# A change to a kernel

A Trainium2 kernel in Tile for eight cores. Each change is traced through the code before it is run; then its result is given, and at the end why.

## The inputs

From the reference program:

~~~python
D_MODEL = 2048
BATCH = 1
SEQ = 256
DEPTH = 1
N_MIXERS = 2
EPS = 1e-6
ML_HEADS = 8
ML_DQK = 128
ML_DV = 256
ML_CHUNK = 64
GATE_CAP = 15.0
SW_HEADS = 32
SW_KV_HEADS = 4
SW_HEAD_DIM = 64
SW_WINDOW = 128
SW_BLOCK = 128
D_FF = 5632
CONV_WIDTH = 3
kernel_name = "hybrid_mlstm_swa_convffn_adaln"
_drawn_inputs = setup_float32
def setup_float32(seed: int = 0) -> dict:
    key = jax.random.key(0)
    ks = jax.random.split(key, 24)
    D, F = D_MODEL, D_FF
    H = ML_HEADS
    ml_in = 2 * H * ML_DQK + 2 * H * ML_DV + 2 * H
    sw_in = (SW_HEADS + 2 * SW_KV_HEADS) * SW_HEAD_DIM
    def nrm(k, shape, scale):
        return jax.random.normal(k, shape, jnp.float32) * scale
    f_bias = jnp.linspace(3.0, 6.0, H, dtype=jnp.float32)
    gate_bias = jnp.concatenate([nrm(ks[4], (H,), 0.1), f_bias + nrm(ks[5], (H,), 0.1)])
    return {
        "x": nrm(ks[0], (BATCH, SEQ, D), 1.0),
        "c": nrm(ks[1], (BATCH, D), 1.0),
        "l0_w_mod": nrm(ks[2], (D, 6 * D), 0.5 * D ** -0.5),
        "l0_b_mod": nrm(ks[3], (6 * D,), 0.01),
        "l0_w_in": nrm(ks[6], (D, ml_in), D ** -0.5),
        "l0_gate_bias": gate_bias,
        "l0_h_norm": 1.0 + nrm(ks[7], (H * ML_DV,), 0.02),
        "l0_w_out": nrm(ks[8], (H * ML_DV, D), (H * ML_DV) ** -0.5),
        "l0_w_up": nrm(ks[9], (D, 2 * F), D ** -0.5),
        "l0_conv_w": nrm(ks[10], (CONV_WIDTH, 2 * F), CONV_WIDTH ** -0.5),
        "l0_conv_b": nrm(ks[11], (2 * F,), 0.01),
        "l0_w_down": nrm(ks[12], (F, D), F ** -0.5),
        "l1_w_mod": nrm(ks[13], (D, 6 * D), 0.5 * D ** -0.5),
        "l1_b_mod": nrm(ks[14], (6 * D,), 0.01),
        "l1_w_qkv": nrm(ks[15], (D, sw_in), D ** -0.5),
        "l1_q_norm": 1.0 + nrm(ks[16], (SW_HEAD_DIM,), 0.02),
        "l1_k_norm": 1.0 + nrm(ks[17], (SW_HEAD_DIM,), 0.02),
        "l1_sinks": nrm(ks[18], (SW_HEADS,), 1.0),
        "l1_w_out": nrm(ks[19], (SW_HEADS * SW_HEAD_DIM, D), (SW_HEADS * SW_HEAD_DIM) ** -0.5),
        "l1_w_up": nrm(ks[20], (D, 2 * F), D ** -0.5),
        "l1_conv_w": nrm(ks[21], (CONV_WIDTH, 2 * F), CONV_WIDTH ** -0.5),
        "l1_conv_b": nrm(ks[22], (2 * F,), 0.01),
        "l1_w_down": nrm(ks[23], (F, D), F ** -0.5),
    }
def setup_float32(seed=0):
    import zlib
    import numpy as np
    out = dict(_drawn_inputs(seed))
    spreads = {}
    factors = {'l0_b_mod': 4.938, 'l0_h_norm': 78.974, 'l0_conv_b': 87.613}
    for name, (base, spread) in spreads.items():
        noise = np.random.default_rng([zlib.crc32(name.encode()), seed]).standard_normal(out[name].shape)
        drawn = base * np.exp(spread * noise) if base else spread * noise
        out[name] = __import__('jax').numpy.asarray(drawn.astype(out[name].dtype))
    for name, factor in factors.items():
        out[name] = (out[name] * factor).astype(out[name].dtype)
    return out
def setup_inputs():
    return {k: jnp.asarray(v).astype(jnp.bfloat16) for k, v in setup_float32(0).items()}
~~~

## The kernel

This version passes the check below.

~~~python
import concourse.bass as bass
import concourse.tile as tile
from concourse import mybir
from concourse.libnrt import PhysicalAddress, get_dma_mask_from_physical, logical_to_physical_core_id
from concourse.masks import make_identity
BF = mybir.dt.bfloat16
F32 = mybir.dt.float32
ACT = mybir.ActivationFunctionType
ALU = mybir.AluOpType
D = 2048
S = 256
NH = 8
DK = 128
DV = 256
FF = 5632
FC = FF // 8
KT = D // 128
EPS = 1e-6
CAP = 15.0
GROUPS = [list(range(8))]
def input_shard_spec():
    return {}
def kernel(tc, ins, outs):
    nc = tc.nc
    with nc.allow_non_contiguous_dma(reason="per-core column slices"), nc.allow_low_precision(
        reason="bf16 operands"
    ):
        _body(tc, nc, ins, outs[0])
def _body(tc, nc, ins, out):
    x_d = ins["x"]
    w_mod = ins["l0_w_mod"]
    w_in = ins["l0_w_in"]
    w_out = ins["l0_w_out"]
    w_up = ins["l0_w_up"]
    w_down = ins["l0_w_down"]
    pe, act, dve, pool, sp = nc.tensor, nc.scalar, nc.vector, nc.gpsimd, nc.sync
    ET = mybir.EngineType
    with (
        tc.sbuf_pool(name="per", bufs=1) as per,
        tc.sbuf_pool(name="wk", bufs=2) as wk,
        tc.sbuf_pool(name="wmp", bufs=3) as wmp,
        tc.psum_pool(name="pm", bufs=5) as pm,
        tc.psum_pool(name="pt", bufs=3) as pt,
        tc.manual_schedule(engines={ET.PE, ET.Activation, ET.DVE, ET.Pool, ET.SP}),
    ):
        def P(shape, dt, name):
            return per.tile(shape, dt, name=name)
        ev0 = P([128, 8, 4], F32, "ev0")
        ev1 = [P([128, 8, 2, 128], BF, f"ev1_{h}") for h in range(2)]
        UC = [128, 129]
        NU = [2 * c + 2 for c in UC]
        ev2 = [P([128, 8, NU[h]], BF, f"ev2_{h}") for h in range(2)]
        PIECES = [(0, 0, 256), (1, 0, 192), (1, 192, 64)]
        ev3 = [P([128, 8, n], BF, f"ev3_{i}") for i, (_, _, n) in enumerate(PIECES)]
        ev4 = [P([128, 8, 256], BF, f"ev4_{t}") for t in range(2)]
        qkx = P([128, 3, S], BF, "qkx")
        shared = [ev0, qkx, *ev1, *ev2, *ev3, *ev4]
        history = []
        last = [4]
        def load(dst, src, depth=4):
            depth = last[0] = max(depth, last[0] - 1)
            i = sp.dma_start(out=dst, in_=src)
            if len(history) >= depth:
                tc.add_manual_dep(i.ins, history[-depth], mybir.DependencyInfo(
                    mybir.DependencyClass.Sync, mybir.DependencyReason.DATA), reason="bounded load queue")
            history.append(i.ins.name)
        c16 = P([16, 128], BF, "c16")
        act.dma_start(out=c16[:], in_=ins["c"][0, :].rearrange("(k p) -> k p", p=128))
        xr = per.tile([128, 2, D], BF, name="xr", tag="big8")
        def load_x(t):
            for h in range(2):
                load(xr[:, t, h * 1024:(h + 1) * 1024], x_d[0, t * 128:(t + 1) * 128, h * 1024:(h + 1) * 1024])
        load_x(0)
        load_x(1)
        pid = nc.partition_id(engines=[ET.SP, ET.Pool, ET.DVE])
        act.preload_act_table_set("natural_log_exp_and_others")
        wmod_v = w_mod.rearrange("(k p) (s n) -> p k s n", p=128, s=6)
        def load_mod(seg, step=4, depth=None):
            w = wmp.tile([128, KT, 256], BF, name=f"wm{seg}", tag="wm")
            k = 0
            while k < KT:
                n = KT - k if KT - k == 4 else step
                load(w[:, k:k + n, :], wmod_v[:, k:k + n, seg, bass.ds(pid * 256, 256)], depth or {4: 4, 2: 5}[step])
                k += n
            return w
        wsc1 = load_mod(1)
        wsh1 = load_mod(0)
        idb = P([128, 128], BF, "idb")
        make_identity(nc, idb[:])
        st = P([14, 128], BF, "st")
        pool.dma_start(out=st[0:12, :], in_=ins["l0_b_mod"].rearrange("(s n) -> s n", s=6)[:, bass.ds(pid * 256, 256)]
                       .rearrange("s (j p) -> s j p", p=128))
        pool.dma_start(out=st[12:14, :], in_=ins["l0_h_norm"][bass.ds(pid * 256, 256)].rearrange("(j p) -> j p", p=128))
        gb = P([128, 2], BF, "gb")
        pool.dma_start(out=gb[:], in_=ins["l0_gate_bias"].rearrange("(a h) -> a h", h=8)[:, bass.ds(pid, 1)]
                       .rearrange("a h -> (a h)").partition_broadcast(128))
        xs = P([128, 2, 256], BF, "xs")
        for t in range(2):
            pool.tensor_copy(xs[:, t, :], xr[:, t, bass.ds(pid * 256, 256)])
        epst = P([128, 1], F32, "epst")
        dve.memset(epst[:], EPS)
        idf = P([128, 128], F32, "idf")
        make_identity(nc, idf[:])
        maskT = P([128, 128], BF, "maskT")
        dve.memset(maskT[:], 0.0)
        pool.affine_select(out=maskT[:], in_=maskT[:], compare_op=ALU.is_ge, fill=-30000.0,
                           base=0, pattern=[[1, 128]], channel_multiplier=-1)
        tri = P([128, 128], F32, "tri")
        dve.memset(tri[:], 1.0)
        pool.affine_select(out=tri[:], in_=tri[:], compare_op=ALU.is_ge, fill=0.0,
                           base=0, pattern=[[1, 128]], channel_multiplier=-1)
        zer = P([128, 512], BF, "zer")
        dve.memset(zer[:], 0.0)
        win_v = w_in.rearrange("(k p) n -> p k n", p=128)
        win = per.tile([128, KT * 784], BF, name="win", tag="win")
        wg = win[:, 0:KT * 16].rearrange("p (k n) -> p k n", k=KT)
        wqk = win[:, KT * 16:KT * 272].rearrange("p (k n) -> p k n", k=KT)
        wv = win[:, KT * 272:KT * 528].rearrange("p (k n) -> p k n", k=KT)
        wo = win[:, KT * 528:KT * 784].rearrange("p (k n) -> p k n", k=KT)
        load(wg[:], win_v[:, :, 6144:6160])
        qk0 = (pid // 2) * 256 + (pid % 2) * 1024
        for k in range(0, KT, 2):
            load(wqk[:, k:k + 2, :], win_v[:, k:k + 2, bass.ds(qk0, 256)], 7)
        for k in range(0, KT, 4):
            load(wv[:, k:k + 4, :], win_v[:, k:k + 4, bass.ds(2048 + pid * 256, 256)])
        for k in range(0, KT, 4):
            load(wo[:, k:k + 4, :], win_v[:, k:k + 4, bass.ds(4096 + pid * 256, 256)])
        wout = P([128, KT, 256], BF, "wout")
        wout_v = w_out.rearrange("(k p) n -> p k n", p=128)
        for k, n in ((0, 3), (3, 3), (6, 3), (9, 3), (12, 4)):
            load(wout[:, k:k + n, :], wout_v[:, k:k + n, bass.ds(pid * 256, 256)], 5)
        wmg1 = load_mod(2, 2)
        wsc2 = load_mod(4, 4, 9)
        wsh2 = load_mod(3, 2)
        wu = P([128, 2, KT, 512], BF, "wu")
        wuc = P([128, 2, KT, 256], BF, "wuc")
        wup_v = w_up.rearrange("(k p) (a n) -> p k a n", p=128, a=2)
        for c in range(3):
            for a in range(2):
                n = 4 if c or a else 2
                for k in range(0, KT, n):
                    dst = wu[:, a, k:k + n, c * 256:(c + 1) * 256] if c < 2 else wuc[:, a, k:k + n, :]
                    load(dst, wup_v[:, k:k + n, a, bass.ds(pid * FC + min(c * 256, FC - 256), 256)], 4 if n == 4 else 5)
        wd = per.tile([128, 6, D], BF, name="wd", tag="win")
        wmg2 = load_mod(5)
        for k in range(6):
            lo = 64 if k == 5 else 0
            for h in range(1 if lo else 2):
                w = D if lo else D // 2
                load(wd[lo:128, k, h * w:(h + 1) * w],
                     w_down[bass.ds(pid * FC + k * 128, 128 - lo), h * w:(h + 1) * w])
        v1 = P([128, 2, 256], BF, "v1")
        aT = P([128, 6, S], BF, "aT")
        onesb = P([128, 1], BF, "onesb")
        onesf = P([128, 128], F32, "onesf")
        negf = P([1, 128], BF, "negf")
        with tc.collective(replica_groups=GROUPS, shared_outs=[b[:] for b in shared], sems=14) as cc:
            sems = list(cc.sems)
            def exchange(dst, src, pattern, rearrange=False):
                sem = sems.pop(0)
                kw = dict(rearrange=pattern) if rearrange else dict(repeat=pattern)
                cc.remote_dma_broadcast_einops(dst, src, remote_sem=sem, **kw)
                cc.wait_inc(sem, 16, acquire=[dst])
            def point_to_point(target, dst, src, engines):
                sem = sems.pop(0)
                for arm in tc.SwitchCoreId([ET.Pool], n=512):
                    rank = arm.logical % 8
                    to = logical_to_physical_core_id(arm.logical - rank + target(rank), arm.node_id_4, trn_type="TRN2")
                    mask, n = 0, 0
                    for e in range(16):
                        if n < engines and get_dma_mask_from_physical(arm.pa.phys, to) >> e & 1:
                            mask, n = mask | 1 << e, n + 1
                    assert n == engines
                    pa = PhysicalAddress.from_phys(to, node_id=arm.node_id_4)
                    cc.remote_dma(dst(rank), src(rank), remote_sem=sem, pid=pa.pnc, routing_id=pa.rid, dma_engine_mask=mask)
                return sem
            pc = pt.tile([128, 16], BF, name="pc", tag="t")
            pe.transpose(pc[:], c16[:], idb[0:16, 0:16])
            ce = wk.tile([128, 16], F32, name="ce")
            act.activation(ce[:], pc[:], ACT.Exp, scale=-1.0)
            dve.tensor_scalar(ce[:], ce[:], 1.0, None, ALU.add)
            dve.reciprocal(ce[:], ce[:])
            sc = P([128, 16], BF, "sc")
            scf = P([128, 16], F32, "scf")
            dve.tensor_tensor(scf[:], ce[:], pc[:], ALU.mult)
            dve.tensor_copy(sc[:], scf[:])
            dve.memset(onesf[:], 1.0)
            dve.memset(onesb[:], 1.0)
            dve.memset(negf[:], -1.0)
            dve.memset(aT[0:64, 5, :], 0.0)
            xnT = P([128, KT, S], BF, "xnT")
            def warm(n):
                pw = pt.tile([128, 512], F32, name="pw", tag="t")
                for _ in range(n):
                    pe.matmul(pw[:], idb[:], zer[:], start=True, stop=True)
            def gemv_start(w):
                ps = [pt.tile([128, 1], F32, name="pg", tag="t") for _ in range(2)]
                for g in range(4):
                    gemv_part(ps, w, g)
                return ps
            def gemv_part(ps, w, g):
                for j in range(2):
                    for k in range(4 * g, 4 * g + 4):
                        pe.matmul(ps[j][:], w[:, k, j * 128:(j + 1) * 128], sc[:, k:k + 1], start=k == 0, stop=k == KT - 1)
            def gemv_end(ps, dst, seg):
                for j in range(2):
                    b = cols[:, seg * 2 + j:seg * 2 + j + 1]
                    if j:
                        act.activation(dst[:, j:j + 1], ps[j][:], ACT.Identity, bias=b)
                    else:
                        dve.tensor_scalar(dst[:, j:j + 1], ps[j][:], b, None, ALU.add)
            def gemv(w, dst, seg):
                gemv_end(gemv_start(w), dst, seg)
            def squares(t):
                ss = wk.tile([128, 2], F32, name="ss")
                for h in range(2):
                    junk = xnT[:, 12:16, :].rearrange("p k t -> p (k t)")
                    act.activation(junk, xr[:, t, h * 1024:(h + 1) * 1024], ACT.Square, accum_out=ss[:, h:h + 1])
                return ss
            def root(ss):
                s1 = wk.tile([128, 1], F32, name="s1")
                dve.tensor_tensor(s1[:], ss[:, 0:1], ss[:, 1:2], ALU.add)
                act.activation(s1[:], s1[:], ACT.Ln, scale=1.0 / D, bias=epst[:])
                act.activation(s1[:], s1[:], ACT.Exp, scale=-0.5)
                return s1
            def normalise(t, h, s1):
                dve.tensor_scalar(xr[:, t, h * 512:(h + 1) * 512], xr[:, t, h * 512:(h + 1) * 512], s1[:], None, ALU.mult)
            def trans(t, k):
                px = pt.tile([128, 4, 128], BF, name="px", tag="t")
                for i in range(4):
                    pe.transpose(px[:, i, :], xr[:, t, (k + i) * 128:(k + i + 1) * 128], idb[:])
                return px
            def evac_x(t, g, px, eng=dve):
                dst = xnT[:, 4 * g:4 * g + 4, t * 128:(t + 1) * 128]
                if eng is act:
                    act.activation(dst, px[:], ACT.Copy)
                else:
                    dve.tensor_copy(dst, px[:])
            cols = P([128, 14], F32, "cols")
            pst = pt.tile([128, 14], BF, name="pst", tag="t")
            warm(6)
            pe.transpose(pst[:], st[:], idb[0:14, 0:14])
            s1 = root(squares(0))
            dve.tensor_copy(cols[:], pst[:])
            dve.tensor_scalar(cols[:, 2:4], cols[:, 2:4], 1.0, None, ALU.add)
            dve.tensor_scalar(cols[:, 8:10], cols[:, 8:10], 1.0, None, ALU.add)
            ss1 = squares(1)
            for g in range(4):
                normalise(0, g, s1)
            pxs0 = []
            for g in range(4):
                pxs0.append(trans(0, 4 * g))
                if g == 2:
                    s1 = root(ss1)
                if g > 0:
                    evac_x(0, g - 1, pxs0[g - 1])
            for g in range(4):
                normalise(1, g, s1)
                if g == 0:
                    evac_x(0, 3, pxs0[3])
            mine0 = P([128, 4], F32, "mine0")
            pg0 = gemv_start(wsc1)
            pg1 = [pm.tile([128, 1], F32, name="pg", tag="m") for _ in range(2)]
            for g in range(4):
                evac_x(1, g, trans(1, 4 * g), act if g in (1, 3) else dve)
                if g == 0:
                    gemv_end(pg0, mine0[:, 2:4], 1)
                if g < 3:
                    gemv_part(pg1, wsh1, g)
            gemv_part(pg1, wsh1, 3)
            gemv_end(pg1, mine0[:, 0:2], 0)
            warm(6)
            exchange(ev0[:], mine0[:], "R p f -> S p R f")
            ccol = P([44, 128], BF, "ccol")
            pool.memset(ccol[:], 0.0)
            for j in range(4):
                src = (ins["l0_conv_w"][j] if j < 3 else ins["l0_conv_b"]).rearrange("(a f) -> a f", a=2)
                r0 = j * 11
                pool.dma_start(out=ccol[r0:r0 + 10, :], in_=src[:, bass.ds(pid * FC, 640)].rearrange("a (t p) -> a t p", p=128))
                pool.dma_start(out=ccol[r0 + 10:r0 + 11, :], in_=src[:, bass.ds(pid * FC + 640, 64)])
            hmT = xnT
            def modulate(eng, dst, src, k):
                r, j = k // 2, k % 2
                if eng is act:
                    act.activation(dst, src, ACT.Identity, scale=ev0[:, r, 2 + j:3 + j], bias=ev0[:, r, j:j + 1])
                else:
                    eng.tensor_scalar(dst, src, ev0[:, r, 2 + j:3 + j], ev0[:, r, j:j + 1], ALU.mult, ALU.add)
            pgt = [pt.tile([128, 16], F32, name=f"pgt{t}", tag="t") for t in range(2)]
            pq = [pm.tile([128, S], F32, name=f"pq{a}", tag="m") for a in range(2)]
            for k in range(KT):
                modulate(act if k % 3 == 2 else dve, hmT[:, k, :], xnT[:, k, :], k)
                for t in range(2):
                    pe.matmul(pgt[t][:], hmT[:, k, t * 128:(t + 1) * 128], wg[:, k, :], start=k == 0, stop=k == KT - 1)
                for a in range(2):
                    pe.matmul(pq[a][:], wqk[:, k, a * 128:(a + 1) * 128], hmT[:, k, :], start=k == 0, stop=k == KT - 1)
            gq = P([128, 2, 2], F32, "gq")
            for t in range(2):
                dve.tensor_tensor(gq[:, t, :], pgt[t][:].rearrange("p (a h) -> p a h", a=2)[:, :, bass.ds(pid, 1)]
                                  .rearrange("p a h -> p (a h)"), gb[:], ALU.add)
            act.activation(qkx[:, 0, :], pq[0][:], ACT.Copy, scale=DK ** -0.25)
            dve.tensor_scalar(qkx[:, 2, :], pq[1][:], DK ** -0.25, None, ALU.mult)
            swap = point_to_point(lambda rank: rank ^ 1, lambda rank: qkx[:, 1, :], lambda rank: qkx[:, 2 - 2 * (rank & 1), :], 16)
            cc.wait_inc(swap, 16, acquire=[qkx[:, 1, :]])
            pv = [pm.tile([128, 256], F32, name=f"pv{t}", tag="m") for t in range(2)]
            def v_proj(u0, u1):
                for k in range(2 * u0, 2 * u1):
                    for t in range(2):
                        pe.matmul(pv[t][:], hmT[:, k, t * 128:(t + 1) * 128], wv[:, k, :], start=k == 0, stop=k == KT - 1)
            v_proj(0, 4)
            gf = gq[:].rearrange("p t c -> p (t c)")
            ge = P([128, 4], F32, "ge")
            act.activation(ge[:], gf, ACT.Exp, scale=-2.0 / CAP)
            dve.tensor_scalar(ge[:], ge[:], 1.0, None, ALU.add)
            dve.reciprocal(ge[:], ge[:])
            gc = P([128, 2, 2], F32, "gc")
            dve.tensor_scalar(gc[:].rearrange("p t c -> p (t c)"), ge[:], 2 * CAP, -CAP, ALU.mult, ALU.add)
            ef = P([128, 2], F32, "ef")
            act.activation(ef[:], gc[:, :, 1], ACT.Exp, scale=-1.0)
            nlf = P([128, 2], F32, "nlf")
            act.activation(nlf[:], ef[:], ACT.Ln, bias=1.0)
            pcs = pt.tile([128, 2], F32, name="pcs", tag="t")
            pe.matmul(pcs[:, 0:1], tri[:], nlf[:, 0:1], start=True, stop=True)
            pe.matmul(pcs[:, 1:2], tri[:], nlf[:, 1:2], start=True, stop=False)
            pe.matmul(pcs[:, 1:2], onesf[:], nlf[:, 0:1], start=False, stop=True)
            acol = P([128, 2], F32, "acol")
            dve.tensor_tensor(acol[:], pcs[:], gc[:, :, 0], ALU.add)
            nF = P([128, 2], F32, "nF")
            dve.tensor_copy(nF[:], pcs[:])
            v_proj(4, 6)
            qT = P([128, S], BF, "qT")
            kT = P([128, S], BF, "kT")
            dve.tensor_copy(qT[:], qkx[:, bass.ds(pid % 2, 1), :].rearrange("p a t -> p (a t)"))
            dve.tensor_copy(kT[:], qkx[:, bass.ds(pid % 2 + 1, 1), :].rearrange("p a t -> p (a t)"))
            psc = pm.tile([128, 3, 128], F32, name="psc", tag="m")
            TS = ((0, 0), (1, 0), (1, 1))
            par = pt.tile([1, 256], F32, name="par", tag="t")
            for t in range(2):
                pe.transpose(par[:, t * 128:(t + 1) * 128], acol[:, t:t + 1], idf[:])
            mrow = P([1, 256], BF, "mrow")
            dve.tensor_tensor_scan(out=mrow[:], data0=zer[0:1, 0:256], data1=par[:], initial=0.0, op0=ALU.max, op1=ALU.max)
            v_proj(6, 7)
            for i, (t, s) in enumerate(TS):
                pe.matmul(psc[:, i, :], kT[:, s * 128:(s + 1) * 128], qT[:, t * 128:(t + 1) * 128], start=True, stop=True)
            v_proj(7, 8)
            for t in range(2):
                act.activation(v1[:, t, :], pv[t][:], ACT.Copy)
            dms = {}
            for t, s in TS:
                pdm = pt.tile([128, 128], F32, name="pdm", tag="t")
                if s == t:
                    pe.matmul(pdm[:], idb[:], maskT[:], start=True, stop=False)
                pe.matmul(pdm[:], negf[:], mrow[:, t * 128:(t + 1) * 128], start=s != t, stop=True)
                dm = P([128, 128], F32, f"dm{t}{s}")
                act.activation(dm[:], pdm[:], ACT.Exp, bias=acol[:, s:s + 1])
                dms[t, s] = dm
            po = [pm.tile([128, 2, 128], F32, name="po", tag="m")]
            def o_proj(t, u0, u1):
                for u in range(u0, u1):
                    j, k = u // KT, u % KT
                    pe.matmul(po[t][:, j, :], wo[:, k, j * 128:(j + 1) * 128], hmT[:, k, t * 128:(t + 1) * 128],
                              start=k == 0, stop=k == KT - 1)
            o_proj(0, 0, 8)
            pcl = pt.tile([128, 2, 2], BF, name="pcl", tag="t")
            for t in range(2):
                pe.transpose(pcl[:, t, 0:1], mrow[:, t * 128:(t + 1) * 128], idb[0:1, 0:1])
            ptl = {}
            for i, (t, s) in enumerate(TS):
                w = P([128, 128], BF, f"ptl{t}{s}")
                dve.tensor_tensor(w[:], dms[t, s][:], psc[:, i, :], ALU.mult)
                ptl[t, s] = w
            em = P([128, 2], F32, "em")
            dve.tensor_tensor(em[:], nF[:], pcl[:, :, 0], ALU.subtract)
            act.activation(em[:], em[:], ACT.Exp)
            o_proj(0, 8, 16)
            pn = [pm.tile([128, 256], F32, name=f"pn{t}", tag="m") for t in range(2)]
            pden = pt.tile([128, 2], F32, name="pden", tag="t")
            ssq = P([128, 2], F32, "ssq")
            for t in range(2):
                for s in range(t + 1):
                    pe.matmul(pden[:, t:t + 1], ptl[t, s][:], onesb[:], start=s == 0, stop=s == t)
            for t in range(2):
                for s in range(t + 1):
                    pe.matmul(pn[t][:], ptl[t, s][:], v1[:, s, :], start=s == 0, stop=s == t)
            o_proj(0, 16, 32)
            rd = P([128, 2], F32, "rd")
            dve.scalar_tensor_tensor(rd[:], pden[:], -1.0, em[:], ALU.mult, ALU.max)
            dve.tensor_tensor(rd[:], rd[:], pden[:], ALU.max)
            dve.scalar_tensor_tensor(rd[:], rd[:], EPS, rd[:], ALU.mult, ALU.mult)
            msq = P([128, 2], F32, "msq")
            def head_norm(t):
                jk = wk.tile([128, 256], BF, name="jk")
                act.activation(jk[:], pn[t][:], ACT.Square, accum_out=ssq[:, t:t + 1])
                act.activation(msq[:, t:t + 1], ssq[:, t:t + 1], ACT.Ln, scale=1.0 / DV, bias=rd[:, t:t + 1])
                act.activation(msq[:, t:t + 1], msq[:, t:t + 1], ACT.Exp, scale=-0.5)
                og = wk.tile([128, 256], BF, name="og")
                dve.tensor_scalar(og[:], pn[t][:], msq[:, t:t + 1], None, ALU.mult)
                return og
            def turn(og):
                pog = pt.tile([128, 2, 128], BF, name="pog", tag="t")
                for j in range(2):
                    pe.transpose(pog[:, j, :], og[:, j * 128:(j + 1) * 128], idb[:])
                w = wk.tile([128, 2, 128], BF, name="ogT")
                for j in range(2):
                    dve.tensor_scalar(w[:, j, :], pog[:, j, :], cols[:, 12 + j:13 + j], None, ALU.mult)
                return w
            def gate(t):
                eo = wk.tile([128, 2, 128], F32, name="eo")
                act.activation(eo[:], po[t][:], ACT.Exp, scale=-1.0)
                act.activation(eo[:], eo[:], ACT.Ln, bias=1.0)
                sg = wk.tile([128, 2, 128], BF, name="sgo")
                act.activation(sg[:], eo[:], ACT.Exp, scale=-1.0)
                return sg
            def send_o(t, ogT, sg):
                o1 = P([128, 2, 128], BF, f"o1_{t}")
                dve.tensor_tensor(o1[:], ogT[:], sg[:], ALU.mult)
                exchange(ev1[t][:], o1[:], "R p j f -> S p R j f")
            xsT = P([128, 2, S], BF, "xsT")
            pxs = pt.tile([128, 2, S], BF, name="pxs", tag="t")
            for j in range(2):
                for t in range(2):
                    pe.transpose(pxs[:, j, t * 128:(t + 1) * 128], xs[:, t, j * 128:(j + 1) * 128], idb[:])
            po.append(pm.tile([128, 2, 128], F32, name="po", tag="m"))
            og0 = head_norm(0)
            sg0 = gate(0)
            o_proj(1, 0, 6)
            ogT0 = turn(og0)
            send_o(0, ogT0, sg0)
            og1 = head_norm(1)
            dve.tensor_copy(xsT[:], pxs[:])
            o_proj(1, 6, 14)
            g1 = P([128, 2], F32, "g1")
            sc2 = P([128, 2], F32, "sc2")
            gemv(wmg1, g1[:], 2)
            ogT1 = turn(og1)
            o_proj(1, 14, 32)
            sg1 = gate(1)
            gemv(wsc2, sc2[:], 4)
            send_o(1, ogT1, sg1)
            ccols = P([128, 44], F32, "ccols")
            pcc = pt.tile([128, 44], BF, name="pcc", tag="t")
            pe.transpose(pcc[:], ccol[:], idb[0:44, 0:44])
            dve.tensor_copy(ccols[:], pcc[:])
            wsum = P([128, 11], F32, "wsum")
            dve.tensor_tensor(wsum[:], ccols[:, 0:11], ccols[:, 11:22], ALU.add)
            dve.tensor_tensor(wsum[:], wsum[:], ccols[:, 22:33], ALU.add)
            warm(2)
            def cw(tap, ft):
                return ccols[:, tap * 11 + ft:tap * 11 + ft + 1]
            x1T = [P([128, 2, 128], F32, f"x1T{t}") for t in range(2)]
            hf = [P([128, NU[t]], BF, f"hf{t}") for t in range(2)]
            x1 = [P([128, 256], F32, f"x1_{t}") for t in range(2)]
            py = []
            def w_out_proj(t, j):
                if j == 0:
                    py.append(pm.tile([128, 2, 128], F32, name="py", tag="m"))
                for k in range(KT):
                    pe.matmul(py[t][:, j, :], wout[:, k, j * 128:(j + 1) * 128], ev1[t][:, k // 2, k % 2, :],
                              start=k == 0, stop=k == KT - 1)
            def residual_sum(t):
                u = UC[t]
                sq = wk.tile([128, 2, 128], BF, name="sq")
                prs = pt.tile([128, 1], F32, name="prs", tag="t")
                for j in range(2):
                    dve.scalar_tensor_tensor(x1T[t][:, j, :], py[t][:, j, :], g1[:, j:j + 1],
                                             xsT[:, j, t * 128:(t + 1) * 128], ALU.mult, ALU.add)
                    act.activation(sq[:, j, :], x1T[t][:, j, :], ACT.Square)
                sqs[t] = (sq, prs)
            sqs = {}
            def scale_hf(t):
                u = UC[t]
                dve.tensor_scalar(hf[t][:, 0:128], x1T[t][:, 0, :], sc2[:, 0:1], None, ALU.mult)
                act.activation(hf[t][:, u:u + 128], x1T[t][:, 1, :], ACT.Copy, scale=sc2[:, 1:2])
            def send_hf(t):
                u = UC[t]
                sq, prs = sqs[t]
                for j in range(2):
                    pe.matmul(prs[:], sq[:, j, :], onesb[:], start=j == 0, stop=j == 1)
                dve.tensor_copy(hf[t][:, 2 * u:2 * u + 1], prs[:])
                dve.tensor_tensor(hf[t][:, 2 * u + 1:2 * u + 2], prs[:], hf[t][:, 2 * u:2 * u + 1], ALU.subtract)
                exchange(ev2[t][:], hf[t][:], "R p f -> S p R f")
            def residual(t):
                pxx = pt.tile([128, 256], F32, name="pxx", tag="t")
                for j in range(2):
                    pe.transpose(pxx[:, j * 128:(j + 1) * 128], x1T[t][:, j, :], idf[:])
                act.activation(x1[t][:], pxx[:], ACT.Copy)
            rb = [P([128, 128], F32, f"rb{t}") for t in range(2)]
            def rstd(t):
                u = UC[t]
                tot = wk.tile([128, 1], F32, name="tot")
                dve.reduce_sum(tot[:], ev2[t][:, :, 2 * u:2 * u + 2], axis=mybir.AxisListType.XY)
                if t == 0:
                    act.activation(tot[:], tot[:], ACT.Ln, scale=1.0 / D, bias=epst[:])
                    act.activation(tot[:], tot[:], ACT.Exp, scale=-0.5)
                    y = tot
                else:
                    I32 = mybir.dt.int32
                    v = wk.tile([128, 1], F32, name="nv")
                    dve.tensor_scalar(v[:], tot[:], 1.0 / D, EPS, ALU.mult, ALU.add)
                    y = wk.tile([128, 1], F32, name="ny")
                    sh = wk.tile([128, 1], I32, name="nsh")
                    dve.tensor_scalar(sh[:], v[:].bitcast(I32), 1, None, ALU.logical_shift_right)
                    dve.tensor_scalar(y[:].bitcast(I32), sh[:], -1, 0x5F3759DF, ALU.mult, ALU.add)
                    w = wk.tile([128, 1], F32, name="nw")
                    for _ in range(2):
                        dve.tensor_tensor(w[:], y[:], y[:], ALU.mult)
                        dve.tensor_scalar(w[:], w[:], v[:], -0.5, ALU.mult, ALU.mult)
                        dve.scalar_tensor_tensor(y[:], w[:], 1.5, y[:], ALU.add, ALU.mult)
                dg = wk.tile([128, 128], F32, name="dg")
                dve.tensor_scalar(dg[:], idf[:], y[:], None, ALU.mult)
                return dg
            def spread(t, dg):
                prb = pt.tile([128, 128], F32, name="prb", tag="t")
                pe.matmul(prb[:], onesf[:], dg[:], start=True, stop=True)
                act.activation(rb[t][:], prb[:], ACT.Copy)
            w_out_proj(0, 0)
            w_out_proj(0, 1)
            residual_sum(0)
            warm(3)
            scale_hf(0)
            send_hf(0)
            gemv(wsh2, hf[1][:, 0:258].rearrange("p (j n) -> p j n", j=2)[:, :, 128], 3)
            residual(0)
            w_out_proj(1, 0)
            w_out_proj(1, 1)
            residual_sum(1)
            scale_hf(1)
            wux = P([128, KT, 2, 64], BF, "wux")
            zz = [P([128, 2 + S], BF, f"zz{ft}") for ft in range(11)]
            bs = P([128, 11], F32, "bs")
            pus = {}
            gates = {}
            acs = {}
            pool.memset(wd[0:64, 5, :], 0.0)
            def mm_up(t, ft, k):
                u = UC[t]
                if ft < 10:
                    a, i = ft // 5, ft % 5
                    w = wu[:, a, k, i * 128:(i + 1) * 128] if i < 4 else wuc[:, a, k, 64:192]
                else:
                    w = wux[:, k].rearrange("p a n -> p (a n)")
                pe.matmul(pus[t, ft][:], w, ev2[t][:, k // 2, (k % 2) * u:(k % 2) * u + u], start=k == 0, stop=k == KT - 1)
            def new_up(t, ft):
                pus[t, ft] = pm.tile([128, UC[t]], F32, name="pu", tag="m")
            def evac(t, ft):
                pu, z = pus[t, ft], zz[ft]
                dve.tensor_tensor(z[:, 2 + t * 128:130 + t * 128], pu[:, 0:128], rb[t][:], ALU.mult)
                if t == 1:
                    ac = wk.tile([128, S], F32, name="ac", bufs=4)
                    acs[ft] = ac
                    sh = pu[:, 128:129]
                    act.activation(bs[:, ft:ft + 1], sh, ACT.Identity, scale=wsum[:, ft:ft + 1], bias=cw(3, ft))
                    act.activation(z[:, 0:2], sh.to_broadcast([128, 2]), ACT.Copy, scale=-1.0)
                    act.activation(ac[:], z[:, 2:258], ACT.Identity, scale=cw(2, ft), bias=bs[:, ft:ft + 1])
            def tap(ft, i):
                z, ac = zz[ft], acs[ft]
                dve.scalar_tensor_tensor(ac[:], z[:, i:i + S], cw(i, ft), ac[:], ALU.mult, ALU.add)
            def gate_of(ft):
                r = slice(64, 128) if ft == 10 else slice(0, 128)
                sg = P([128, S], BF, f"sg{ft}")
                act.activation(sg[r, :], acs[ft][0:r.stop - r.start, :], ACT.Silu)
                gates[ft] = sg
            def product(ft):
                ac = acs[ft]
                if ft < 10:
                    dve.tensor_tensor(aT[:, ft - 5, :], gates[ft - 5][:], ac[:], ALU.mult)
                else:
                    dve.tensor_tensor(aT[64:128, 5, :], gates[10][64:128, :], ac[64:128, :], ALU.mult)
            convs = []
            products = []
            def finish_conv(between=lambda: None):
                ft = convs.pop(0) if convs else None
                if ft is not None:
                    tap(ft, 1)
                between()
                if ft is not None:
                    tap(ft, 0)
                    if ft < 5 or ft == 10:
                        gate_of(ft)
                while products:
                    product(products.pop(0))
                if ft is not None and ft >= 5:
                    products.append(ft)
            g2 = P([128, 2], F32, "g2")
            g2p = P([128, 2, 2], BF, "g2p")
            g2b = P([128, 256], F32, "g2b")
            def g2_gemv():
                gemv(wmg2, g2, 5)
                dve.tensor_copy(g2p[:, 0, :], g2[:])
                dve.tensor_tensor(g2p[:, 1, :], g2[:], g2p[:, 0, :], ALU.subtract)
            def g2_spread():
                pgb = pt.tile([128, 256], F32, name="pgb", tag="t")
                for j in range(2):
                    for i in range(2):
                        pe.matmul(pgb[:, j * 128:(j + 1) * 128], g2p[:, i, j:j + 1].to_broadcast([128, 128]), idb[:],
                                  start=i == 0, stop=i == 1)
                dve.tensor_copy(g2b[:], pgb[:])
            def extra(eng, a, k0, k1):
                for k in range(k0, k1, 4):
                    eng.tensor_copy(wux[:, k:k + 4, a], wuc[:, a, k:k + 4, 192:256])
            def group(t, fts, hooks={}):
                for ft in fts:
                    new_up(t, ft)
                for k in range(KT):
                    for ft in fts:
                        mm_up(t, ft, k)
                    if k in hooks:
                        hooks[k]()
                if t or rb_ready:
                    for ft in fts:
                        evac(t, ft)
            def second_half(fts):
                for ft in fts:
                    new_up(1, ft)
                    for k in range(KT):
                        mm_up(1, ft, k)
                    if dgs:
                        if ft == fts[0]:
                            continue
                        spread(1, dgs.pop())
                        evac(1, fts[0])
                        convs.append(fts[0])
                    finish_conv(lambda: evac(1, ft))
                    convs.append(ft)
            dgs = []
            rb_ready = []
            def hook1():
                send_hf(1)
                dgs.append(rstd(0))
            group(0, [0, 1], {1: hook1})
            spread(0, dgs.pop())
            act.preload_act_table_set("silu_and_others")
            rb_ready.append(0)
            evac(0, 0)
            evac(0, 1)
            dgs.append(rstd(1))
            residual(1)
            second_half([0, 1])
            group(0, [5, 6])
            second_half([5, 6])
            for fts in ([2, 3], [7, 8]):
                group(0, fts)
                second_half(fts)
            group(0, [4])
            extra(dve, 0, 0, 16)
            second_half([4])
            group(0, [9])
            extra(dve, 1, 0, 16)
            second_half([9])
            group(0, [10])
            second_half([10])
            finish_conv()
            finish_conv()
            part_ = per.tile([128, 2 * D], BF, name="part", tag="big8")
            part, o = [], 0
            for _, _, n in PIECES:
                part.append(part_[:, o:o + 8 * n].rearrange("p (s c) -> p s c", s=8))
                o += 8 * n
            KD = [0, 1, 2, 3, 4, 5]
            def down_bank(t, b, ks, pd):
                for k in ks:
                    rhs = wd[:, k, :].rearrange("p (s c) -> p s c", s=8)[:, :, b * 64:(b + 1) * 64]
                    pe.matmul(pd[:].rearrange("p (s c) -> p s c", s=8), aT[:, k, t * 128:(t + 1) * 128], rhs,
                              start=k == KD[0], stop=k == KD[-1])
            def down_out(t, b, pd, eng):
                i = 0 if t == 0 else 1 + b // 3
                dst = part[i][:, :, b * 64 - PIECES[i][1]:b * 64 - PIECES[i][1] + 64]
                src = pd[:].rearrange("p (s c) -> p s c", s=8)
                if eng is act:
                    act.activation(dst, src, ACT.Copy)
                else:
                    dve.tensor_copy(dst, src)
            def send_part(i):
                exchange(ev3[i][:], part[i], "R p S f -> S p R f", rearrange=True)
            def final_sum(i):
                n = PIECES[i][2]
                if i == 0:
                    f = wk.tile([128, n], F32, name="f0", bufs=1)
                    dve.reduce_sum(f[:], ev3[0][:].rearrange("p r f -> p f r"), axis=mybir.AxisListType.X)
                else:
                    f = pt.tile([128, n], F32, name="pf", tag="t")
                    for r in range(8):
                        pe.matmul(f[:], idb[:], ev3[i][:, r, :], start=r == 0, stop=r == 7)
                return f
            def final_part(i):
                t, c, n = PIECES[i]
                f = final_sum(i)
                f1 = wk.tile([128, 256], F32, name="f1")
                dve.tensor_tensor(f1[:, 0:n], f[:], g2b[:, c:c + n], ALU.mult)
                fin = P([128, n], BF, f"fin{i}")
                dve.tensor_tensor(fin[:], f1[:, 0:n], x1[t][:, c:c + n], ALU.add)
                return fin
            def final(i, fin):
                t, c, n = PIECES[i]
                exchange(ev4[t][:, :, c:c + n], fin[:], "R p f -> S p R f")
                if c + n == 256:
                    with tc.If(pid == 0):
                        sp.dma_start(out=out[0, t * 128:(t + 1) * 128, :], in_=ev4[t][:].rearrange("p r f -> p (r f)"))
            banks = [pm.tile([128, 512], F32, name="pd", tag="m") for _ in range(4)]
            for k in KD:
                if k == KD[-1]:
                    g2_gemv()
                for b in range(4):
                    down_bank(0, b, [k], banks[b])
            for b in range(4):
                down_out(0, b, banks[b], act if b % 2 else dve)
            send_part(0)
            for b in range(4):
                pd = pm.tile([128, 512], F32, name="pd", tag="m")
                down_bank(1, b, KD, pd)
                if b < 3:
                    down_out(1, b, pd, act)
                    if b == 0:
                        g2_spread()
                    if b == 1:
                        f0 = final_part(0)
                    if b == 2:
                        send_part(1)
                else:
                    down_out(1, b, pd, act)
                    send_part(2)
            final(0, f0)
            final(1, final_part(1))
            final(2, final_part(2))
~~~

## The check

Each version is built for the chip and then run in the instruction-level simulator with its race detector on. The run must end, and the outputs must be finite and agree with the reference within bounds. A version can fail by a data race, a semaphore race, a deadlock, NaN or inf, wrong values, a read of memory that it has not written, or a refusal by the build. The simulator fills memory that was never written with NaN and refuses most reads of bytes that still belong to an earlier tile. Tile gives a tile its slot at its first write; tiles of one tag take their slots in the order in which the code first writes them, while other ready work may be reordered; a deadlock over slots is found when the kernel is built.

## Change 1, to the kernel above

~~~diff
--- before.py
+++ after.py
@@ -130,7 +130,7 @@
         for k, n in ((0, 3), (3, 3), (6, 3), (9, 3), (12, 4)):
             load(wout[:, k:k + n, :], wout_v[:, k:k + n, bass.ds(pid * 256, 256)], 5)
         wmg1 = load_mod(2, 2)
-        wsc2 = load_mod(4, 4, 9)
+        wsc2 = load_mod(4, 2)
         wsh2 = load_mod(3, 2)
         wu = P([128, 2, KT, 512], BF, "wu")
         wuc = P([128, 2, KT, 256], BF, "wuc")
@@ -261,15 +261,15 @@
             mine0 = P([128, 4], F32, "mine0")
             pg0 = gemv_start(wsc1)
             pg1 = [pm.tile([128, 1], F32, name="pg", tag="m") for _ in range(2)]
-            for g in range(4):
-                evac_x(1, g, trans(1, 4 * g), act if g in (1, 3) else dve)
+            for g in range(3):
+                evac_x(1, g, trans(1, 4 * g), act if g == 1 else dve)
                 if g == 0:
                     gemv_end(pg0, mine0[:, 2:4], 1)
-                if g < 3:
-                    gemv_part(pg1, wsh1, g)
+                gemv_part(pg1, wsh1, g)
             gemv_part(pg1, wsh1, 3)
             gemv_end(pg1, mine0[:, 0:2], 0)
-            warm(6)
+            evac_x(1, 3, trans(1, 12))
+            warm(5)
             exchange(ev0[:], mine0[:], "R p f -> S p R f")
             ccol = P([44, 128], BF, "ccol")
             pool.memset(ccol[:], 0.0)
@@ -452,16 +452,16 @@
             py = []
             def w_out_proj(t, j):
                 if j == 0:
-                    py.append(pm.tile([128, 2, 128], F32, name="py", tag="m"))
+                    py.append([pm.tile([128, 128], F32, name="py", tag="m") for _ in range(2)])
                 for k in range(KT):
-                    pe.matmul(py[t][:, j, :], wout[:, k, j * 128:(j + 1) * 128], ev1[t][:, k // 2, k % 2, :],
+                    pe.matmul(py[t][j][:], wout[:, k, j * 128:(j + 1) * 128], ev1[t][:, k // 2, k % 2, :],
                               start=k == 0, stop=k == KT - 1)
             def residual_sum(t):
                 u = UC[t]
                 sq = wk.tile([128, 2, 128], BF, name="sq")
                 prs = pt.tile([128, 1], F32, name="prs", tag="t")
                 for j in range(2):
-                    dve.scalar_tensor_tensor(x1T[t][:, j, :], py[t][:, j, :], g1[:, j:j + 1],
+                    dve.scalar_tensor_tensor(x1T[t][:, j, :], py[t][j][:], g1[:, j:j + 1],
                                              xsT[:, j, t * 128:(t + 1) * 128], ALU.mult, ALU.add)
                     act.activation(sq[:, j, :], x1T[t][:, j, :], ACT.Square)
                 sqs[t] = (sq, prs)
@@ -613,12 +613,6 @@
                     new_up(1, ft)
                     for k in range(KT):
                         mm_up(1, ft, k)
-                    if dgs:
-                        if ft == fts[0]:
-                            continue
-                        spread(1, dgs.pop())
-                        evac(1, fts[0])
-                        convs.append(fts[0])
                     finish_conv(lambda: evac(1, ft))
                     convs.append(ft)
             dgs = []
@@ -634,8 +628,15 @@
             evac(0, 1)
             dgs.append(rstd(1))
             residual(1)
-            second_half([0, 1])
-            group(0, [5, 6])
+            for ft in (0, 1):
+                new_up(1, ft)
+                for k in range(KT):
+                    mm_up(1, ft, k)
+            group(0, [5, 6], {3: lambda: spread(1, dgs.pop())})
+            for ft in (0, 1):
+                evac(1, ft)
+                convs.append(ft)
+            finish_conv()
             second_half([5, 6])
             for fts in ([2, 3], [7, 8]):
                 group(0, fts)
@@ -643,19 +644,18 @@
             group(0, [4])
             extra(dve, 0, 0, 16)
             second_half([4])
-            group(0, [9])
             extra(dve, 1, 0, 16)
-            second_half([9])
-            group(0, [10])
-            second_half([10])
-            finish_conv()
-            finish_conv()
+            for ft in (10, 9):
+                group(0, [ft])
+                second_half([ft])
+            while convs or products:
+                finish_conv()
             part_ = per.tile([128, 2 * D], BF, name="part", tag="big8")
             part, o = [], 0
             for _, _, n in PIECES:
                 part.append(part_[:, o:o + 8 * n].rearrange("p (s c) -> p s c", s=8))
                 o += 8 * n
-            KD = [0, 1, 2, 3, 4, 5]
+            KD = [0, 1, 2, 3, 5, 4]
             def down_bank(t, b, ks, pd):
                 for k in ks:
                     rhs = wd[:, k, :].rearrange("p (s c) -> p s c", s=8)[:, :, b * 64:(b + 1) * 64]
@@ -697,7 +697,7 @@
                         sp.dma_start(out=out[0, t * 128:(t + 1) * 128, :], in_=ev4[t][:].rearrange("p r f -> p (r f)"))
             banks = [pm.tile([128, 512], F32, name="pd", tag="m") for _ in range(4)]
             for k in KD:
-                if k == KD[-1]:
+                if k == KD[-2]:
                     g2_gemv()
                 for b in range(4):
                     down_bank(0, b, [k], banks[b])
~~~

### Trace

1. Hunks in the diff's order.
   - `wsc2 = load_mod(4, 2)`: smaller pieces and queue depth 5 instead of 9; tag "wm" (3 slots).
   - The x transpose loop runs g = 0..2. `evac_x(1, 3, trans(1, 12))` moves behind `gemv_end(pg1, ...)`, on DVE; `warm(5)`.
   - `py` becomes two [128,128] F32 tiles per t, tag "m" of `pm` (5 banks).
   - `residual_sum` reads `py[t][j][:]`.
   - `second_half` loses its `dgs` branch.
   - Halves (1,0) and (1,1) are written out by hand. `spread(1, ...)` becomes a hook at k = 3 of `group(0, [5, 6])`, and the evacuations follow that group.
   - Tail: `extra(dve, 1, ...)` moves before ft 10, ft 10 goes before ft 9, and the drain is a while loop. KD ends 5, 4.
   - `g2_gemv` runs at `KD[-2]`.

2. Does `load_mod(4, 2)` still cover 16 k-tiles? From `n = KT - k if KT - k == 4 else step`: k = 0,2,4,6,8,10 take 2 each, and k = 12 takes 4. That is 7 loads ending at 16. `{4: 4, 2: 5}[2]` gives 5. In `load`, depth becomes max(5, last-1); the preceding `wout` loads used 5 and `load_mod(2, 2)` used 5, so it stays 5. `history[-5]` exists and names an earlier SP DMA, so the edge points backwards. The slot order is wm1, wm0, wm2, wm4: wm4 needs wm1's slot, freed by `gemv_start(wsc1)`, which depends only on `sc` and wm1. No cycle is formed.

3. Are all xnT blocks written before `modulate`? The loop writes g = 0, 1, 2 for t = 1, and the moved line writes g = 3 (k = 12..15). All four are present, ahead of the `modulate` loop. The `junk` view of `xnT[:, 12:16, :]` is written by `squares(1)` on ACT well before, so the later DVE copy is the final value. `xr[:, 1, 1536:2048]` was scaled by `normalise(1, 3, s1)` earlier on DVE. `gemv_part(pg1, wsh1, g)` runs for g = 0, 1, 2 and then 3: start at k = 0, stop at k = 15, each once.

4. Slots of `pt` (3) there: pg0 takes two and px(1,0) the third; `gemv_end(pg0)` at g = 0 frees two. px for 1 and 2 are copied by ACT and DVE. px(1,3) and then pw follow, and then pgt0, pgt1. Every release (evac_x) precedes in its queue what needs it. PE reaches the transposes for g = 3 after `gemv_part(pg1, wsh1, 3)`, and DVE copies them after `gemv_end`; neither waits on something issued later.

5. Does the split `py` fit in five banks? The "m" order before it is psc, po0, pn0, pn1, po1, then py00, py01, py10, py11. py00 can take psc's slot, freed by the `ptl` multiplies. py01 needs po0 or pn0, freed by `gate(0)` and `head_norm(0)`. py10 and py11 need pn0/pn1/po1, freed by `head_norm` and `gate(1)`, all written earlier. First writes go j = 0 then j = 1, as created. `residual_sum(t)` takes one PSUM tensor input plus SBUF `xsT`, with shapes [128,128] throughout. Each group has its own bank, with start at k = 0.

6. The up-projection slots: pu00, pu01 are evacuated before pu10, pu11 are followed by new work. Then T0=pu00, T1=pu01, T2=pu10, T3=pu11, T4=pu05, T5=pu06. At T5 the four live tiles are pu10, pu11, pu05, pu06, and pu06 can reuse T0, whose readers are `evac(0, 0)`. Next, `pu15` can use T1, and pu16 can use T4, freed by `evac(0, 5)`. With five banks this does not lock.

7. Could the hook at k = 3 block PE? `spread(1, dgs.pop())` needs `dg` from `dgs.append(rstd(1))`. That stands on DVE behind `evac(0, 0)` and `evac(0, 1)` and needs ev2[1], which `mm_up(1, ...)` already required. `evac(0, 5)`, which waits for PE's group, is later on DVE. `dgs` holds exactly one entry, since the first was popped by `spread(0, ...)`. `prb` is a "t" bank, so its start flag leaves the open pu05 and pu06 sums alone. The Trainium skill's PSUM page limits a start matmul's clearing to its own bank.
   `rb[1]` is written there by ACT, and its first reader is `evac(1, 0)` after the group. `evac(0, 5)` reads only `rb[0]`, through `if t or rb_ready`.

8. Conv bookkeeping, by hand. After the group, convs = [0, 1] with two `ac` tiles. The bare `finish_conv()` taps 0 and gates 0. At ft 5: pop 1, evac 5, gate 1. At ft 6: pop 5, evac 6, products [5]. At ft 2: pop 6, evac 2, product 5 with gates[0], products [6]. At ft 3: pop 2, gate 2, product 6. At 7: pop 3, gate 3. At 8: pop 7, products [7]. At 4: pop 8, product 7, products [8]. At 10: pop 4, gate 4, product 8. At 9: pop 10, gate 10, products [10]. Drain: pop 9, product 10, products [9]; then convs is empty and product 9 uses gates[4]. The loop ends with every ft done.

9. The `ac` ring (bufs=4) has order 0,1,5,6,2,3,7,8,4,10,9. Allocation 4 (ft 2) needs ac0: gated. Allocation 5 (ft 3) needs ac1: gated at ft 5. Allocation 6 (ft 7) needs ac5: product at ft 2. Allocation 7 (ft 8) needs ac6: product at ft 3. Allocations 8, 9 and 10 need ac2, ac3 and ac7, last read at ft 3, 7 and 4. Each last reader precedes the new write in code order.

10. Is `wux` filled before ft 10? `extra(dve, 0, ...)` and `extra(dve, 1, ...)` cover a = 0, 1 and k = 0..15, both ahead of `group(0, [10])`. Their source `wuc` is loaded for both a; those loads wait on nothing DVE issues afterwards.

11. Down projection: `start=k == KD[0]` is k = 0 and `stop=k == KD[-1]` is k = 4; all six k occur once. aT[:, 5] comes from `product(10)` plus the zeroed lower half, and aT[:, 4] from `product(9)`; both precede. `wd[0:64, 5, :]` is zeroed by Pool. `g2_gemv` before k = 5 takes two "t" banks, and its DVE part stands behind the products. `banks` needs four "m" banks, all pu tiles being evacuated by then. g2b is still spread before `final_part(0)`.

12. Activation functions after `act.preload_act_table_set("silu_and_others")`: Copy, Identity and Silu; `rstd(1)` stays on DVE, so the move brings no Exp or Ln behind it. Exchanges and their semaphores keep their order.

13. Nothing found leads to a failure. The riskiest new access is `evac(1, 0)` held across `group(0, [5, 6])`, with four live "m" banks and `rb[1]` made mid-group; `tc.psum_pool(name="pm", bufs=5)` and the hook `{3: lambda: spread(1, dgs.pop())}` close it. The forecast is a pass.

Verdict before the run: it passes the check (chance of passing: 90 in 100).

### Result

The version passed the check.

## Why change 1 passed

A near version read memory that it had not written, or went out of bounds:

~~~text
concourse.bass_interp.WorkerFailure: Worker process crashed during simulation: 1 (exit code 1), 2 (exit code 1), 3 (exit code 1), 4 (exit code 1), 5 (exit code 1), 6 (exit code 1), 7 (exit code 1), 8 (exit code 1)
Worker 1 raised RuntimeError: Attempt to read data for sbuf tensor aT_271 (id: 40) accessed memory that's uninitialized
(The other workers' errors are in this exception's `raised`, and on stderr.)
~~~

From that version to this one:

~~~diff
--- before.py
+++ after.py
@@ -637,4 +637,5 @@
                 evac(1, ft)
                 convs.append(ft)
+            finish_conv()
             second_half([5, 6])
             for fts in ([2, 3], [7, 8]):
@@ -648,6 +649,6 @@
                 group(0, [ft])
                 second_half([ft])
-            finish_conv()
-            finish_conv()
+            while convs or products:
+                finish_conv()
             part_ = per.tile([128, 2 * D], BF, name="part", tag="big8")
             part, o = [], 0
~~~

The delicate place is the delayed convolution queue. `product(9)` is the only writer of `aT[:, 4, :]`, through `dve.tensor_tensor(aT[:, ft - 5, :], ...)`, and it runs one `finish_conv()` after ft 9 is popped.

In this version the bare `finish_conv()` after `convs.append(ft)` takes out ft 0. One ft then waits at every later step: ft 10 pops 4, ft 9 pops 10, and convs ends as [9]. The drain's first trip pops 9, runs product 10 and leaves products [9]; the second runs product 9. `while convs or products:` keeps calling until both lists are empty.

The near version lacks that call, so two ft wait: ft 10 pops 8, ft 9 pops 4, and convs ends as [10, 9]. Its two tail calls pop 10 and 9 and stop with products [9]. `aT[:, 4, :]` is never written, yet `down_bank` reads it at k = 4. The message names `aT_271` as uninitialized and gives no slice; by the count, products 5, 6, 7, 8 and 10 are issued, so `aT[:, 4, :]` is the only part of `aT` left without a writer.

By the count either differing line alone would get product 9 issued; neither alone was run. The deciding rule comes from the code and the message: every ft from 5 to 10 needs its product before the down projection.

On a chip. No chip run of this version is shown, and a pass in the simulator leaves that open.

The trace in hindsight. No step's conclusion proves false here; the words "depends only on `sc` and wm1" in step 2 leave out the "t" banks that `gemv_start(wsc1)` also needs, which step 4 takes up. Step 8 decided the case: recounted, it gives one waiting ft from ft 5 on, convs [9] before the drain, and two drain trips ending in product 9. Step 11 ties that product to `aT[:, 4]`. Step 13 named `evac(1, 0)` and `rb[1]` as the riskiest access; the near run shows that the drain was at least as delicate. The pass settles, for the simulator, the five-bank doubt of steps 5 and 6, the spread inside the group in step 7 and the four-slot `ac` order of step 9. Nothing rested on left-out lines.

To carry over. When a change alters how many items wait in a software-delayed queue such as `convs` and `products`, run the queue by hand to its end and check that the drain empties both lists before the result is read.
